# A change to a kernel

A Trainium2 kernel in Tile. Each change is traced through the code before it is run; then its result is given, and at the end why.

## The inputs

From the reference program:

~~~python
D_MODEL = 1024
BATCH = 1
SEQ = 512
DEPTH = 2
N_HEADS = 16
HEAD_DIM = D_MODEL // N_HEADS
HD = N_HEADS * HEAD_DIM
D_FF = ((8 * D_MODEL + 3 * 256 - 1) // (3 * 256)) * 256
PLE_DIM = 256
BLOCK_Q = 128
N_A = DEPTH // 2
N_B = DEPTH - N_A
EPS = 1e-6
kernel_name = 'yoco_stickbreak_fox_hybrid'
_drawn_inputs = setup_inputs
def setup_inputs(seed: int = 0) -> dict:
    key = jax.random.key(seed)
    ks = jax.random.split(key, 20)
    f32 = jnp.float32
    def w(k, shape, fan_in, extra=1.0):
        return jax.random.normal(k, shape, f32) * (fan_in ** -0.5) * extra
    def gain(k, shape):
        return 1.0 + 0.05 * jax.random.normal(k, shape, f32)
    res_scale = (2.0 * DEPTH) ** -0.5
    return {
        'x': jax.random.normal(ks[0], (BATCH, SEQ, D_MODEL), f32),
        'p': jax.random.normal(ks[1], (DEPTH, BATCH, SEQ, PLE_DIM), f32),
        'attn_norm_g': gain(ks[2], (DEPTH, D_MODEL)),
        'sb_w_qkv': w(ks[3], (N_A, D_MODEL, 3 * HD), D_MODEL),
        'sb_w_o': w(ks[4], (N_A, HD, D_MODEL), HD, res_scale),
        'shared_norm_g': gain(ks[5], (D_MODEL,)),
        'shared_w_kvf': w(ks[6], (D_MODEL, 2 * HD + N_HEADS), D_MODEL),
        'shared_b_f': 0.1 * jax.random.normal(ks[7], (N_HEADS,), f32),
        'shared_k_norm_g': gain(ks[8], (HEAD_DIM,)),
        'fox_w_q': w(ks[9], (N_B, D_MODEL, HD), D_MODEL),
        'fox_q_norm_g': gain(ks[10], (N_B, HEAD_DIM)),
        'fox_w_o': w(ks[11], (N_B, HD, D_MODEL), HD, res_scale),
        'ffn_norm_g': gain(ks[12], (DEPTH, D_MODEL)),
        'ffn_w_gu': w(ks[13], (DEPTH, D_MODEL, 2 * D_FF), D_MODEL),
        'ffn_w_d': w(ks[14], (DEPTH, D_FF, D_MODEL), D_FF, res_scale),
        'ple_norm_g': gain(ks[15], (DEPTH, D_MODEL)),
        'ple_w_gate': w(ks[16], (DEPTH, D_MODEL, D_MODEL), D_MODEL),
        'ple_w_proj': w(ks[17], (DEPTH, PLE_DIM, D_MODEL), PLE_DIM, res_scale),
    }
def setup_inputs(seed=0):
    import zlib
    import numpy as np
    out = dict(_drawn_inputs(seed))
    spreads = {}
    factors = {'attn_norm_g': 2.671,
     'shared_norm_g': 3.205,
     'shared_b_f': 5.806,
     'shared_k_norm_g': 8.0,
     'fox_q_norm_g': 6.839,
     'ple_norm_g': 8.0}
    for name, (base, spread) in spreads.items():
        noise = np.random.default_rng([zlib.crc32(name.encode()), seed]).standard_normal(out[name].shape)
        drawn = base * np.exp(spread * noise) if base else spread * noise
        out[name] = __import__('jax').numpy.asarray(drawn.astype(out[name].dtype))
    for name, factor in factors.items():
        out[name] = (out[name] * factor).astype(out[name].dtype)
    return out
~~~

## The kernel

This version passes the check below.

~~~python
from contextlib import ExitStack, nullcontext
import numpy as np
import concourse.bass as bass
import concourse.tile as tile
from concourse import mybir
from concourse.masks import make_identity
from concourse._compat import with_exitstack
F32 = mybir.dt.float32
F32R = mybir.dt.float32r
AF = mybir.ActivationFunctionType
ALU = mybir.AluOpType
PSUM = bass.MemoryType.PSUM
P = 128
S = 512
ND = 8
NF = 22
NH = 16
NP = 8
EPS = 1e-6
EXPLN = "natural_log_exp_and_others"
LASTS = [(0, 384), (384, 128)]
FULL = [(0, 512)]
G_ATTN = (0, 32)
G_FFN = (8, 40)
G_PLE = (16, 48)
G_SHARED = 24
C_KG, C_QG, C_BF = 56, 57, 58
NG = 60
WO_SPLIT = 4
I32 = mybir.dt.int32
BF16 = mybir.dt.bfloat16
def run(steps):
    while True:
        try:
            next(steps)
        except StopIteration as e:
            return e.value
class Filler:
    def __init__(self):
        self.queue = []
    def add(self, name, steps):
        self.queue.append((name, steps))
    def pump(self, n):
        while n > 0 and self.queue:
            try:
                next(self.queue[0][1])
                n -= 1
            except StopIteration:
                self.queue.pop(0)
                n -= 1
    def finish(self, name):
        while any(q[0] == name for q in self.queue):
            self.pump(1)
    def drain(self):
        while self.queue:
            self.pump(1)
@with_exitstack
def trunk(ctx, tc, xT, pT, small, wf, wall, out, dump=None):
    nc = tc.nc
    dump = dump or {}
    const = ctx.enter_context(tc.tile_pool(name="const", bufs=1))
    res = ctx.enter_context(tc.tile_pool(name="res", bufs=1))
    wpool = ctx.enter_context(tc.tile_pool(name="wpool", bufs=3))
    tp = ctx.enter_context(tc.tile_pool(name="tp", bufs=4))
    ppool = {}
    dpool = ctx.enter_context(tc.tile_pool(name="dpool", bufs=1, space=bass.MemoryType.DRAM))
    sm = const.tile([P, NG], F32, name="sm")
    nc.sync.dma_start(sm, small)
    h = []
    for k in range(ND):
        h.append(res.tile([P, S], F32, name=f"h{k}", tag=f"h{k}"))
    ident = const.tile([P, P], F32, name="ident")
    make_identity(nc, ident)
    identb = const.tile([P, P], BF16, name="identb")
    nc.vector.tensor_copy(identb, ident)
    masks = []
    for i, (op, fill) in enumerate(((ALU.is_gt, -1.0e30), (ALU.is_ge, 1.0e30))):
        mf = tp.tile([P, S], F32, name="mf", tag="ta")
        nc.gpsimd.memset(mf[:, :P], 0.0)
        nc.gpsimd.affine_select(out=mf[:, :P], in_=mf[:, :P], pattern=[[1, P]], compare_op=op,
                                fill=fill, base=0, channel_multiplier=-1)
        mb = const.tile([P, P], BF16, name=f"mask{i}")
        nc.vector.tensor_copy(mb, mf[:, :P])
        masks.append(mb)
    one = const.tile([P, 1], F32, name="one")
    nc.vector.memset(one, 1.0)
    gq8 = const.tile([P, 1], F32, name="gq8")
    nc.vector.tensor_scalar_mul(gq8, sm[:, C_QG:C_QG + 1], -0.125)
    def table(name):
        tc.keep_in_program_order(nc.scalar.preload_act_table_set(name))
    def minus(out, a, b):
        nc.vector.tensor_tensor(out, a, b.bitcast(F32), ALU.subtract)
    raws, units = {}, {}
    gains = {}
    state = {"unit": 0, "block": 0, "low": "vector"}
    NU = wall.shape[0]
    def fetch(u):
        raws[u] = wpool.tile([P, 1024], F32, name=f"raw{u}", tag="raw", bufs=2)
        nc.sync.dma_start(raws[u], wall[u])
    def load_unit(u):
        if u not in raws:
            fetch(u)
        raw = raws.pop(u)
        wh = wpool.tile([P, 1024], F32R, name=f"wh{u}", tag="wh", bufs=WBUFS)
        wl = wpool.tile([P, 1024], F32R, name=f"wl{u}", tag="wl", bufs=WBUFS)
        if u in gains:
            c0, nk = gains[u]
            n = 1024 // nk
            for k in range(nk):
                c, g = slice(k * n, (k + 1) * n), sm[:, c0 + k:c0 + k + 1]
                nc.scalar.activation(wh[:, c], raw[:, c], AF.Copy, scale=g)
                nc.vector.scalar_tensor_tensor(wl[:, c], raw[:, c], g, wh[:, c].bitcast(F32),
                                               ALU.mult, ALU.subtract)
        else:
            nc.scalar.copy(wh, raw)
            if state["low"] == "dma":
                nc.scalar.activation(wl, raw, AF.Copy, scale=-1.0)
                nc.gpsimd.dma_start(wl, wall[u], accum_op=ALU.add)
            else:
                minus(wl, raw, wh)
        units[u] = (wh, wl)
    def block(b, nb=1):
        u = b // 8
        while state["unit"] <= min(u + AHEAD, NU - 1):
            load_unit(state["unit"])
            state["unit"] += 1
        wh, wl = units[u]
        c = (b % 8) * P
        return wh[:, c:c + nb * P], wl[:, c:c + nb * P]
    def take(n):
        b = state["block"]
        state["block"] = b + n
        return b
    bh = [res.tile([P, ND, S], F32R, name=f"bh{i}", tag=f"bh{i}") for i in range(2)]
    bl = [res.tile([P, ND, S], F32R, name=f"bl{i}", tag=f"bl{i}") for i in range(2)]
    acc = res.tile([P, S], F32, name="acc")
    def emit_x(k, buf, gcol, square=True, c0=0, cn=S):
        c = slice(c0, c0 + cn)
        xh, xl, x = bh[buf][:, k, c], bl[buf][:, k, c], h[k][:, c]
        if gcol is None:
            nc.scalar.copy(xh, x)
            minus(xl, x, xh)
        else:
            g = sm[:, gcol + k:gcol + k + 1]
            nc.scalar.activation(xh, x, AF.Copy, scale=g)
            nc.vector.scalar_tensor_tensor(xl, x, g, xh.bitcast(F32), ALU.mult, ALU.subtract)
        if square:
            add_square(k, c0, cn)
    def add_square(k, c0=0, cn=S):
        c = slice(c0, c0 + cn)
        if k == 0:
            nc.scalar.activation(acc[:, c], h[k][:, c], AF.Square)
        else:
            sq = tp.tile([P, S], F32, name="sq", tag="ta")
            nc.scalar.activation(sq[:, :cn], h[k][:, c], AF.Square)
            nc.vector.tensor_tensor(acc[:, c], acc[:, c], sq[:, :cn], ALU.add)
    def newton(m, n, i):
        r = tp.tile([P, n], F32, name="r", tag=f"r{i}")
        u = tp.tile([P, n], F32, name="u", tag=f"u{i}")
        nc.vector.tensor_single_scalar(u.bitcast(I32), m.bitcast(I32), 1, op=ALU.arith_shift_right)
        nc.vector.tensor_scalar(r.bitcast(I32), u.bitcast(I32), -1.0, float(0x5F3759DF),
                                op0=ALU.mult, op1=ALU.add)
        for _ in range(3):
            nc.vector.tensor_tensor(u, r, r, ALU.mult)
            nc.vector.scalar_tensor_tensor(u, u, -0.5, m, ALU.mult, ALU.mult)
            nc.vector.scalar_tensor_tensor(r, u, 1.5, r, ALU.add, ALU.mult)
        return r
    def pin(mm, first):
        if first:
            tc.keep_in_program_order(mm)
    def norm_sums(pool=None, tag="d"):
        ps = (pool or ppool["d"]).tile([P, S], F32, name="ssq", tag=tag)
        for j in range(4):
            pin(nc.tensor.matmul(ps[:, j:j + 1], acc[:, j * P:(j + 1) * P], one, start=True, stop=True),
                j == 0)
        m = tp.tile([P, 4], F32, name="m", tag="m")
        nc.vector.tensor_scalar(m, ps[:, :4], 1.0 / 1024, EPS, op0=ALU.mult, op1=ALU.add)
        return m, newton(m, 4, 4)
    def norm_spread(r, pool, tag):
        pb = pool.tile([P, S], F32, name="pb", tag=tag)
        for j in range(4):
            pin(nc.tensor.matmul(pb[:, j * P:(j + 1) * P], r[:, j:j + 1].to_broadcast([P, P]), ident,
                                 start=True, stop=True), j == 0)
        rb = tp.tile([P, S], F32, name="rb", tag="rb", bufs=1)
        nc.scalar.copy(rb, pb)
        return rb
    def norm_bounce(r):
        row = dpool.tile([4, P], F32, name="row", tag="row", bufs=2)
        nc.sync.dma_start(row.rearrange("j p -> p j"), r)
        rb = tp.tile([P, S], F32, name="rb", tag="rb", bufs=1)
        nc.sync.dma_start(rb, row.rearrange("j p -> (j p)").unsqueeze(0).to_broadcast([P, S]))
        return rb
    def mm3(ps, wblk, xh, xl, first, last):
        wh, wl = wblk
        nc.tensor.matmul(ps, wh, xh, start=first, stop=False)
        nc.tensor.matmul(ps, wh, xl, start=False, stop=False)
        nc.tensor.matmul(ps, wl, xh, start=False, stop=last)
    def dense_steps(b0, xs, c0=0, cn=S):
        ps = ppool["d"].tile([P, S], F32, name="ps", tag="d")
        for i, (xh, xl) in enumerate(xs):
            mm3(ps[:, :cn], block(b0 + i), xh[:, c0:c0 + cn], xl[:, c0:c0 + cn],
                i == 0, i == len(xs) - 1)
            if i < len(xs) - 1:
                yield
        return ps
    def dense(*args):
        return run(dense_steps(*args))
    def operand(buf, ks=range(ND)):
        return [(bh[buf][:, k, :], bl[buf][:, k, :]) for k in ks]
    def grow(n, ps, c0=0, cn=S):
        nc.vector.tensor_tensor(h[n][:, c0:c0 + cn], h[n][:, c0:c0 + cn], ps[:, :cn], ALU.add)
    def ffn(layer, buf, g_next):
        last = layer == 1
        with tc.tile_pool(name=f"pf{layer}", bufs=8, space=PSUM, reuse_waits="tile") as ppool["d"], \
                tc.tile_pool(name=f"ffn{layer}", bufs=1, reuse_waits="tile") as fp, \
                tc.tile_pool(name=f"fft{layer}", bufs=2, reuse_waits="tile") as ft:
            NO = NF - ND
            eh = fp.tile([P, NO, S], F32R, name="eh")
            el = fp.tile([P, NO, S], F32R, name="el")
            acts = operand(1 - buf) + [(eh[:, f, :], el[:, f, :]) for f in range(NO)]
            xs = operand(buf)
            table("silu_and_others")
            rb = None
            waiting = []
            def gated():
                f, g, u = waiting.pop(0)
                s = ft.tile([P, S], F32, name="s", tag="s")
                nc.vector.tensor_tensor(s, g, rb, ALU.mult)
                nc.scalar.activation(s, s, AF.Silu)
                nc.vector.tensor_tensor(s, s, u, ALU.mult)
                nc.vector.tensor_tensor(s, s, rb, ALU.mult)
                ah, al = acts[f]
                nc.scalar.copy(ah, s)
                minus(al, s, ah)
            for f in range(NF):
                g = dense(take(8), xs)
                u = dense(take(8), xs)
                waiting.append((f, g, u))
                if f == 0:
                    m, r = norm_sums()
                elif f == 1:
                    rb = norm_bounce(r)
                    gated()
                    gated()
                else:
                    gated()
            table("sigmoid_and_others")
            pf = ft.tile([P, 2, S], F32, name="pf", tag="pf", bufs=1)
            ph = ft.tile([P, 2, S], F32R, name="ph", tag="ph", bufs=1)
            pl = ft.tile([P, 2, S], F32R, name="pl", tag="pl", bufs=1)
            nc.sync.dma_start(pf, pT[layer].rearrange("p (k s) -> p k s", k=2))
            nc.scalar.copy(ph, pf)
            minus(pl, pf, ph)
            for n in range(ND):
                grow(n, dense(take(NF), acts))
                emit_x(n, buf, G_PLE[layer])
            dumph(f"h_ffn{layer}")
            px = [(ph[:, k, :], pl[:, k, :]) for k in range(2)]
            tiles = [(n, 0, S) for n in range(ND)]
            tiles[-1:] = [(ND - 1, c0, cn) for c0, cn in LASTS]
            def gate():
                n, c0, cn, pp, pg = waiting.pop(0)
                s = ft.tile([P, S], F32, name="s", tag="s")
                nc.vector.tensor_tensor(s[:, :cn], pg[:, :cn], rb[:, c0:c0 + cn], ALU.mult)
                nc.scalar.activation(s[:, :cn], s[:, :cn], AF.Sigmoid)
                nc.vector.tensor_tensor(s[:, :cn], s[:, :cn], pp[:, :cn], ALU.mult)
                grow(n, s, c0, cn)
                if last:
                    nc.sync.dma_start(out[:, n * S + c0:n * S + c0 + cn], h[n][:, c0:c0 + cn])
                else:
                    emit_x(n, 1 - buf, g_next, True, c0, cn)
            blocks = [take(10) for n in range(ND)]
            for i, (n, c0, cn) in enumerate(tiles):
                if i == 0:
                    pp = dense(blocks[n], px, c0, cn)
                pg = dense(blocks[n] + 2, xs, c0, cn)
                if i > 0:
                    pp = dense(blocks[n], px, c0, cn)
                waiting.append((n, c0, cn, pp, pg))
                if i == 0:
                    m, r = norm_sums()
                elif i == 1:
                    rb = norm_bounce(r)
                    gate()
                    gate()
                else:
                    gate()
            dumph(f"h_ple{layer}")
    def dumph(name):
        if name in dump:
            for k in range(ND):
                nc.sync.dma_start(dump[name][:, k * S:(k + 1) * S], h[k])
    def attention(layer, buf):
        stick = layer == 0
        mask = masks[layer]
        xs = operand(buf)
        with tc.tile_pool(name=f"pa{layer}", bufs=1, space=PSUM, reuse_waits="tile") as pa, \
                tc.tile_pool(name=f"pz{layer}", bufs=ZB[layer], space=PSUM, reuse_waits="tile") as pz, \
                tc.tile_pool(name=f"pd{layer}", bufs=3, space=PSUM, reuse_waits="tile") as ppool["d"], \
                tc.tile_pool(name=f"at1{layer}", bufs=1, reuse_waits="tile") as a1, \
                tc.tile_pool(name=f"at2{layer}", bufs=2, reuse_waits="tile") as a2:
            w3h = a1.tile([P, 512], F32R, name="w3h")
            w3l = a1.tile([P, 512], F32R, name="w3l")
            w2h = a1.tile([P, 640], F32R, name="w2h")
            w2l = a1.tile([P, 640], F32R, name="w2l")
            w1h = a1.tile([P, 256], F32R, name="w1h")
            w1l = a1.tile([P, 256], F32R, name="w1l")
            nc.gpsimd.memset(w2h[:, 512:640].bitcast(F32), 0.0)
            nc.gpsimd.memset(w2l[:, 512:640].bitcast(F32), 0.0)
            vq = {}
            def by_token(xs, emit, halves=((0,), (1,))):
                b = take(16)
                for hs in halves:
                    pss = {t2: ppool["d"].tile([P, 2, 256], F32, name="psv", tag="d") for t2 in hs}
                    for k in range(ND):
                        wh, wl = block(b + 2 * k, 2)
                        for t2, ps in pss.items():
                            for st in range(2):
                                c = (t2 * 2 + st) * P
                                xh, xl = xs[k][0][:, c:c + P], xs[k][1][:, c:c + P]
                                first = k == 0 and st == 0
                                lastk = k == ND - 1 and st == 1
                                nc.tensor.matmul(ps[:, st], xh, wh, start=first, stop=False)
                                nc.tensor.matmul(ps[:, st], xh, wl, start=False, stop=False)
                                nc.tensor.matmul(ps[:, st], xl, wh, start=False, stop=lastk)
                        if k < ND - 1:
                            yield
                    for t2, ps in pss.items():
                        emit(t2 * 2, ps)
                    if hs[-1] == 0:
                        yield
            def value_tile(q):
                vq[q] = a2.tile([P, 4, 4, 2, 64], F32R, name="v", tag="v")
                return vq[q]
            def keep_values(v, r):
                def emit(t0, ps):
                    src = ps.rearrange("p s (a d) -> p s a d", a=4)
                    if r is None:
                        vh, vl = v[:, t0:t0 + 2, :, 0, :], v[:, t0:t0 + 2, :, 1, :]
                        nc.scalar.copy(vh, src)
                        minus(vl, src, vh)
                    else:
                        for st in range(2):
                            rc = r[:, t0 + st:t0 + st + 1]
                            vh, vl = v[:, t0 + st, :, 0, :], v[:, t0 + st, :, 1, :]
                            nc.scalar.activation(vh, src[:, st], AF.Copy, scale=rc)
                            nc.vector.scalar_tensor_tensor(vl, src[:, st], rc, vh.bitcast(F32),
                                                           ALU.mult, ALU.subtract)
                return emit
            def values(q, r):
                yield from by_token(xs, keep_values(value_tile(q), r))
            if stick:
                ys = operand(1 - buf)
                held = []
                run(by_token(ys, lambda t0, ps: held.append((t0, ps)), ((0, 1),)))
                m, r = norm_sums(pz, "z")
                keep = keep_values(value_tile(0), r)
                for t0, ps in held:
                    keep(t0, ps)
                v1 = by_token(ys, keep_values(value_tile(1), r))
                for _ in range(6):
                    next(v1)
                rb = norm_spread(r, pz, "z")
                run(v1)
                def normalise():
                    for k in range(ND):
                        y = tp.tile([P, S], F32, name="y", tag="ta")
                        nc.vector.scalar_tensor_tensor(
                            y, h[k], sm[:, G_ATTN[0] + k:G_ATTN[0] + k + 1], rb, ALU.mult, ALU.mult)
                        nc.scalar.copy(xs[k][0], y)
                        minus(xs[k][1], y, xs[k][0])
                        yield
                norm = normalise()
            oh, ol = bh[1 - buf], bl[1 - buf]
            if not stick:
                wfr = tp.tile([P, S], F32, name="wfr", tag="ta")
                nc.sync.dma_start(wfr[:, :P], wf)
                w3 = wfr[:, :P].rearrange("p (k n) -> p k n", k=8)
                nc.vector.tensor_tensor(
                    w3, w3, sm[:, G_SHARED:G_SHARED + 8].unsqueeze(2).to_broadcast([P, 8, 16]), ALU.mult)
                wfs = tp.tile([P, S], F32R, name="wfs", tag="ta")[:, :384].rearrange("p (k n) -> p k n", k=8)
                nc.gpsimd.memset(wfs.bitcast(F32), 0.0)
                nc.scalar.copy(wfs[:, :, :16], w3)
                minus(wfs[:, :, 32:48], w3, wfs[:, :, :16])
            def forget():
                fps = ppool["d"].tile([P, S], F32, name="fps", tag="d")
                for k in range(ND):
                    last = k == ND - 1
                    if not last:
                        nc.tensor.matmul(fps[:48], wfs[:, k, :], xs[k][0], start=k == 0, stop=False)
                    nc.tensor.matmul(fps[:16], wfs[:, k, :16], xs[k][1], start=False, stop=False)
                    if last:
                        nc.tensor.matmul(fps[:48], wfs[:, k, :], xs[k][0], start=False, stop=True)
                zf = tp.tile([P, S], F32, name="zf", tag="ta")
                nc.scalar.copy(zf[:16], fps[32:48])
                nc.vector.tensor_tensor(zf[:16], zf[:16], fps[:16], ALU.add)
                nc.vector.tensor_tensor(zf[:16], zf[:16], rb[:16], ALU.mult)
                nc.vector.tensor_scalar_add(zf[:16], zf[:16], sm[:16, C_BF:C_BF + 1])
                ef = tp.tile([P, S], F32, name="ef", tag="ta")
                nc.scalar.activation(ef[:16], zf[:16], AF.Abs)
                nc.scalar.activation(ef[:16], ef[:16], AF.Exp, scale=-1.0)
                nc.scalar.activation(ef[:16], ef[:16], AF.Ln, bias=1.0)
                nc.vector.scalar_tensor_tensor(zf[:16], zf[:16], 0.0, ef[:16], ALU.min, ALU.subtract)
                gex = tp.tile([P, S], F32, name="gex", tag="ta")[:16]
                nc.vector.tensor_tensor_scan(gex, zf[:16], zf[:16], 0.0, ALU.add, ALU.bypass)
                nc.vector.tensor_tensor(gex, zf[:16], gex, ALU.subtract)
                if "gex" in dump:
                    nc.sync.dma_start(dump["gex"], gex)
                gdram = dpool.tile([16, S], F32, name="gdram")
                nc.sync.dma_start(gdram, gex)
                return gdram
            dd = {}
            def put(p, qs, qsc, ks, ksc):
                qd = [a2.tile([P, S], F32R, name="qd", tag="qd", bufs=4) for _ in range(2)]
                kd = [a2.tile([P, S], F32R, name="kd", tag="kd", bufs=4) for _ in range(2)]
                ke = [a2.tile([P, S], F32R, name="ke", tag="ke", bufs=4) for _ in range(2)]
                mine = [slice(0, 64), slice(64, 128)]
                other = [slice(64, 128), slice(0, 64)]
                def sc(s, i):
                    return s if isinstance(s, float) else s[mine[i]]
                def split(hi, hp, lo, lp, x, scale):
                    for i in range(2):
                        nc.scalar.activation(hi[i][hp[i]], x[mine[i]], AF.Copy, scale=sc(scale, i))
                    for i in range(2):
                        nc.vector.scalar_tensor_tensor(lo[i][lp[i]], x[mine[i]], sc(scale, i),
                                                       hi[i][hp[i]].bitcast(F32), ALU.mult, ALU.subtract)
                def put_q(qs):
                    split(qd, mine, qd, other, qs, qsc)
                def put_k(ks):
                    split(ke, mine, kd, mine, ks, ksc)
                    for i in range(2):
                        for a, b in ((kd, ke), (ke, kd)):
                            nc.gpsimd.dma_start(a[i][other[i]].bitcast(F32), b[i][mine[i]].bitcast(F32))
                k = yield from ks
                put_k(k)
                yield
                q = yield from qs
                put_q(q)
                for i in range(2):
                    dd[2 * p + i] = (qd[i], kd[i], ke[i])
            def qk(p):
                kb, qb = take(8), take(8)
                yield from put(p, dense_steps(qb, xs), 0.125, dense_steps(kb, xs), 1.0)
            def raw_qk(p):
                kb, qb = take(8), take(8)
                def steps(b):
                    g = dense_steps(b, ys)
                    for i in range(ND):
                        try:
                            next(g)
                        except StopIteration as e:
                            ps = e.value
                        else:
                            if i % 4 == 2:
                                next(norm, None)
                            yield
                    t = tp.tile([P, S], F32, name="qk0", tag="ta")
                    nc.vector.tensor_tensor(t, ps, rb, ALU.mult)
                    next(norm, None)
                    return t
                yield from put(p, steps(qb), 0.125, steps(kb), 1.0)
                if p == RAW_PAIRS - 1:
                    run(norm)
            qn = {}
            tok = {"r": None}
            def group(g, before=None):
                for what in "qk":
                    t = a2.tile([P, 4, 256], F32, name="qn", tag="qn" + what, bufs=1)
                    qn[g, what] = t
                    def emit(t0, ps):
                        flat = ps.rearrange("p s (a d) -> p (s a) d", a=4)
                        sq = tp.tile([P, 8, 64], F32, name="sqn", tag="ta")
                        nc.scalar.activation(sq, flat, AF.Square)
                        mm = tp.tile([P, 8], F32, name="mm", tag="mm")
                        nc.vector.tensor_reduce(mm, sq, mybir.AxisListType.X, ALU.add)
                        m3 = mm.rearrange("p (s a) -> p s a", s=2)
                        nc.vector.scalar_tensor_tensor(
                            m3, m3, 1.0 / 64, tok["em"][:, t0:t0 + 2].unsqueeze(2).to_broadcast([P, 2, 4]),
                            ALU.mult, ALU.add)
                        r2 = tp.tile([P, 8], F32, name="r2", tag="r2")
                        u2 = tp.tile([P, 8], F32, name="u2", tag="u2")
                        nc.scalar.activation(r2, mm, AF.Ln)
                        nc.scalar.activation(r2, r2, AF.Exp, scale=-0.5)
                        nc.vector.tensor_tensor(u2, r2, r2, ALU.mult)
                        nc.vector.scalar_tensor_tensor(u2, u2, -0.5, mm, ALU.mult, ALU.mult)
                        nc.vector.scalar_tensor_tensor(r2, u2, 1.5, r2, ALU.add, ALU.mult)
                        nc.vector.tensor_tensor(
                            t[:, t0:t0 + 2].rearrange("p s (a d) -> p (s a) d", a=4), flat,
                            r2.unsqueeze(2).to_broadcast([P, 8, 64]), ALU.mult)
                    if what == "q" and before is not None:
                        held = []
                        yield from by_token(xs, lambda t0, ps: held.append((t0, ps)), ((0, 1),))
                        before()
                        for a in held:
                            emit(*a)
                    else:
                        yield from by_token(xs, emit)
                    if what == "q":
                        yield
            def expand(p):
                def turned(what):
                    def f():
                        ps = pz.tile([P, S], F32, name="qt", tag="n", bufs=1)
                        for st in range(4):
                            nc.tensor.transpose(ps[:, st * P:(st + 1) * P],
                                                qn[p // 2, what][:, st, (p % 2) * P:(p % 2 + 1) * P], ident)
                        return ps
                        yield
                    return f()
                yield from put(p, turned("q"), gq8, turned("k"), sm[:, C_KG:C_KG + 1])
            def scores(zt, c, n, d, j, s0):
                qd, kd, ke = d
                t = slice(j * P, (j + 1) * P)
                nc.tensor.matmul(zt[:, c:c + n], qd[:, t], ke[:, s0:s0 + n], start=True, stop=False)
                nc.tensor.matmul(zt[:, c:c + n], qd[:, t], kd[:, s0:s0 + n], start=False, stop=False)
                cm = c + j * P - s0
                nc.tensor.matmul(zt[:, cm:cm + P], identb, mask, start=False, stop=True)
            TILES = [[(0, 0, 512)], [(1, 0, 384)], [(2, 0, 256), (3, 256, 128)]]
            ww = {}
            def front(hd):
                d = dd.pop(hd)
                ws = {}
                if not stick:
                    gb = a2.tile([P, S], F32, name="gb", tag="gb")
                    nc.gpsimd.dma_start(gb, gdram[hd:hd + 1, :].to_broadcast([P, S]))
                for ti, segs in enumerate(TILES):
                    n = sum(sg[2] for sg in segs)
                    z = pz.tile([P, S], F32, name="z", tag="z")
                    if ti == 2:
                        scores(z, 128, 256, d, 3, 256)
                    scores(z, 0, segs[0][2], d, segs[0][0], segs[0][0] * P)
                    z = z[:, :n]
                    w = a2.tile([P, S], F32, name="w", tag="w", bufs=WB[layer])
                    if stick:
                        e = tp.tile([P, S], F32, name="e", tag="ta")
                        nc.scalar.activation(e[:, :n], z, AF.Sigmoid, scale=-1.0)
                        nc.scalar.activation(w[:, :n], z, AF.Sigmoid)
                        for j, c, m in segs:
                            nc.vector.tensor_tensor_scan(e[:, c:c + m], e[:, c:c + m], e[:, c:c + m], 1.0,
                                                         ALU.mult, ALU.bypass)
                            nc.vector.tensor_tensor(w[:, c + 1:c + m], w[:, c + 1:c + m],
                                                    e[:, c:c + m - 1], ALU.mult)
                    else:
                        mx = a2.tile([P, 4], F32, name="mx", tag="mx", bufs=4)
                        ns = len(segs)
                        for si, (j, c, m) in enumerate(segs):
                            nc.vector.tensor_tensor_reduce(
                                w[:, c:c + m], z[:, c:c + m], gb[:, j * P:], 1.0, 3.0e38,
                                ALU.add, ALU.min, mx[:, si:si + 1])
                        for si, (j, c, m) in enumerate(segs):
                            nc.scalar.activation(w[:, c:c + m], w[:, c:c + m], AF.Exp, scale=-1.0,
                                                 bias=mx[:, si:si + 1], accum_out=mx[:, 2 + si:3 + si])
                        nc.vector.reciprocal(mx[:, 2:2 + ns], mx[:, 2:2 + ns])
                        for si, (j, c, m) in enumerate(segs):
                            nc.scalar.activation(w[:, c:c + m], w[:, c:c + m], AF.Copy,
                                                 scale=mx[:, 2 + si:3 + si])
                    for j, c, m in segs:
                        ws[j] = (w, c)
                    if ti < 2:
                        yield
                ww[hd] = ws
            at = {}
            def back(hd):
                ws = ww.pop(hd)
                p, i = hd // 2, hd % 2
                if i == 0:
                    at[p] = a2.tile([P, S], F32, name="at", tag="at", bufs=1)
                po = pa.tile([P, S], F32, name="po", tag="v")
                v = vq[hd // 4]
                def blk(j, s):
                    w, c = ws[j]
                    return w[:, c + (s - j) * P:c + (s - j + 1) * P]
                groups = [
                    ([(j, 3) for j in range(4)], w3h, w3l, [(3, 0, 512)]),
                    ([(j, 2) for j in range(3)] + [(0, 0)], w2h, w2l, [(2, 0, 384), (0, 384, 256)]),
                    ([(0, 1), (1, 1)], w1h, w1l, [(1, 0, 256)]),
                ]
                def turn(gi):
                    blks, th, tl, uses = groups[gi]
                    n = len(blks) * P
                    pt = pa.tile([P, S], F32, name="pt", tag="t", bufs=TB[layer])
                    for bi, (j, s) in enumerate(blks):
                        nc.tensor.transpose(pt[:, bi * P:(bi + 1) * P], blk(j, s), ident)
                    nc.scalar.copy(th[:, :n], pt[:, :n])
                    minus(tl[:, :n], pt[:, :n], th[:, :n])
                def product(gi, low):
                    blks, th, tl, uses = groups[gi]
                    for s, c, m in uses:
                        vv = v[:, s, hd % 4].rearrange("p a d -> p (a d)")
                        nc.tensor.matmul(po[:, :m], vv, (tl if low else th)[:, c:c + m],
                                         start=gi == 0 and not low, stop=gi == 2 and low)
                turn(0)
                yield
                turn(1)
                yield
                product(0, False)
                yield
                turn(2)
                yield
                product(1, False)
                product(0, True)
                yield
                product(2, False)
                product(1, True)
                product(2, True)
                mine = slice(64 * i, 64 * i + 64)
                other = slice(64 - 64 * i, 128 - 64 * i)
                a = at[p]
                nc.scalar.copy(a[mine], po[other])
                nc.vector.tensor_tensor(a[mine], a[mine], po[mine], ALU.add)
                if i == 1:
                    nc.scalar.copy(oh[:, p, :], a)
                    minus(ol[:, p, :], a, oh[:, p, :])
            state["low"] = LOW[layer]
            fill = Filler()
            if stick:
                run(raw_qk(0))
            else:
                def sums():
                    m, tok["r"] = norm_sums()
                    tok["em"] = a1.tile([P, 4], F32, name="em")
                    nc.vector.tensor_scalar_mul(tok["em"], m, EPS)
                run(group(0, sums))
                rb = norm_bounce(tok["r"])
                run(expand(0))
                gdram = forget()
            for e in attn_order(layer)[3 if stick else 2:]:
                i = int(e[1:])
                fill.add(e, (raw_qk(i) if i < RAW_PAIRS else qk(i)) if e[0] == "p" else expand(i) if e[0] == "e" else
                         group(i) if e[0] == "g" else values(i, tok["r"]))
            def first_part():
                for n in range(ND):
                    ps = yield from dense_steps(take(WO_SPLIT), operand(1 - buf, range(WO_SPLIT)))
                    grow(n, ps)
                    yield
            run(front(0))
            with (tc.manual_schedule(engines={mybir.EngineType.PE}) if PIN[layer] else nullcontext()):
                for hd in range(NH):
                    if hd == 2 * WO_SPLIT:
                        fill.add("wo", first_part())
                    if hd + 1 < NH:
                        fill.finish(f"{'p' if stick else 'e'}{(hd + 1) // 2}")
                        f = front(hd + 1)
                    else:
                        f = iter(())
                    if hd % 4 == 0:
                        fill.finish(f"v{hd // 4}")
                    g = back(hd)
                    for what, n in STEPS[layer]:
                        next(f if what == "f" else g, None)
                        fill.pump(n)
                    run(g)
            fill.drain()
            state["low"] = "vector"
            if "o" in dump:
                nc.sync.dma_start(dump["o"].rearrange("p (k s) -> p k s", k=8), oh.bitcast(F32))
            late = operand(1 - buf, range(WO_SPLIT, NP))
            bs = [take(len(late)) for n in range(ND)]
            early = []
            for n in range(2):
                ps = ppool["d"].tile([P, S], F32, name="ps", tag="d")
                for i, (xh, xl) in enumerate(late[:-1]):
                    mm3(ps, block(bs[n] + i), xh, xl, i == 0, False)
                early.append(ps)
            for n in range(ND):
                if n < len(early):
                    ps = early[n]
                    mm3(ps, block(bs[n] + len(late) - 1), *late[-1], False, True)
                else:
                    ps = dense(bs[n], late)
                grow(n, ps)
                emit_x(n, buf, G_FFN[layer])
            dumph(f"h_att{layer}")
    for i, b in enumerate(unit_kinds(1)):
        if b is not None:
            gains[U_LAYER1 + i] = {"a0": (G_ATTN[1], 4), "a1": (G_ATTN[1] + 4, 4),
                                   "s0": (G_SHARED, 4), "s1": (G_SHARED + 4, 4)}[b]
    table("sigmoid_and_others")
    for k in range(ND):
        nc.sync.dma_start(h[k], xT[:, k * S:(k + 1) * S])
        if k in (0, 4):
            fetch(k // 4)
    for k in range(ND):
        emit_x(k, 1, G_ATTN[0], False)
        if k in (0, 4):
            load_unit(state["unit"])
            state["unit"] += 1
    for k in range(ND):
        add_square(k)
    attention(0, 0)
    ffn(0, 0, None)
    if "stop1" in dump:
        return
    table(EXPLN)
    attention(1, 1)
    ffn(1, 1, None)
AHEAD = 3
WBUFS = 4
LOW = ("vector", "vector")
ZB = (2, 1)
TB = (2, 2)
WB = (6, 4)
RAW_PAIRS = 2
PIN = (0, 0)
STEPS = [
    [("f", 1), ("f", 1), ("f", 2), ("g", 2), ("g", 1), ("g", 1), ("g", 1), ("g", 2), ("g", 1)],
    [("f", 1), ("f", 2), ("g", 2), ("f", 2), ("g", 1), ("g", 1), ("g", 1), ("g", 2), ("g", 2)],
]
def attn_order(layer):
    if layer == 0:
        return ["v0", "v1", "p0", "p1", "p2", "p3", "v2", "p4", "p5", "v3", "p6", "p7"]
    return ["g0", "e0", "v0", "e1", "g1", "e2", "v1", "e3", "g2", "e4", "v2", "e5", "g3", "e6", "v3", "e7"]
def unit_kinds(layer):
    r = []
    for e in attn_order(layer):
        r += {"v": ["s0", "s1"], "p": ["q", "k"], "g": ["a0", "a1", "s0", "s1"], "e": []}[e[0]]
    return r
U_ATT = 24 + 8
U_FFN = 44 + 22
U_PLE = 10
U_LAYER1 = U_ATT + U_FFN + U_PLE
def tiles(w):
    K, N = w.shape
    return w.reshape(K // P, P, N // P, P).transpose(0, 2, 1, 3)
def layout(i):
    f = {k: np.asarray(v) for k, v in i.items()}
    blocks = []
    def ntile(t, n):
        blocks.extend(t[k, n] for k in range(t.shape[0]))
    def attn(layer, wq, wk, wv, wo):
        tq, tk, tv, to = map(tiles, (wq, wk, wv, wo))
        for e in attn_order(layer):
            i = int(e[1:])
            for t in {"v": [tv], "g": [tq, tk]}.get(e[0], []):
                for k in range(ND):
                    blocks.extend((t[k, 2 * i], t[k, 2 * i + 1]))
            if e[0] == "p":
                ntile(tk, i)
                ntile(tq, i)
        for ks in (range(WO_SPLIT), range(WO_SPLIT, NP)):
            for n in range(ND):
                blocks.extend(to[k, n] for k in ks)
    for layer in range(2):
        if layer == 0:
            w = f["sb_w_qkv"][0]
            attn(0, w[:, :1024], w[:, 1024:2048], w[:, 2048:], f["sb_w_o"][0])
        else:
            w = f["shared_w_kvf"]
            attn(1, f["fox_w_q"][0], w[:, :1024], w[:, 1024:2048], f["fox_w_o"][0])
        tgu, td = tiles(f["ffn_w_gu"][layer]), tiles(f["ffn_w_d"][layer])
        for t in range(NF):
            ntile(tgu, t)
            ntile(tgu, NF + t)
        for n in range(ND):
            ntile(td, n)
        tg, tp = tiles(f["ple_w_gate"][layer]), tiles(f["ple_w_proj"][layer])
        for n in range(ND):
            ntile(tp, n)
            ntile(tg, n)
    wall = np.stack(blocks).reshape(-1, 8, P, P).transpose(0, 2, 1, 3).reshape(-1, P, 1024)
    def back(a, n):
        return a[::-1].T.reshape(n, P, S).transpose(1, 0, 2).reshape(P, n * S)
    def cols(g):
        return g.reshape(ND, P).T
    small = np.zeros((P, NG), np.float32)
    for l in range(2):
        for nm, c in (("attn_norm_g", G_ATTN), ("ffn_norm_g", G_FFN), ("ple_norm_g", G_PLE)):
            small[:, c[l]:c[l] + ND] = cols(f[nm][l])
    small[:, G_SHARED:G_SHARED + ND] = cols(f["shared_norm_g"])
    small[:, C_KG] = np.tile(f["shared_k_norm_g"], 2)
    small[:, C_QG] = np.tile(f["fox_q_norm_g"][0], 2)
    small[:NH, C_BF] = f["shared_b_f"]
    wfl = f["shared_w_kvf"][:, 2048:].reshape(ND, P, NH).transpose(1, 0, 2).reshape(P, ND * NH)
    c = np.ascontiguousarray
    return {
        "in_x_dram": c(back(f["x"][0], ND)),
        "in_p_dram": c(np.stack([back(f["p"][l, 0], 2) for l in range(2)])),
        "in_small_dram": small,
        "in_wf_dram": c(wfl),
        "in_w_dram": c(wall),
    }
def kernel(**inputs):
    import concourse.bacc as _bacc
    from concourse.bass_utils import run_bass_kernel_spmd as _run
    nc = _bacc.Bacc("TRN2", target_bir_lowering=False, num_devices=1)
    arrays = layout(inputs)
    args = [nc.dram_tensor(n, a.shape, mybir.dt.from_np(a.dtype), kind="ExternalInput").ap()
            for n, a in arrays.items()]
    o = nc.dram_tensor("out_0_dram", (P, ND * S), F32, kind="ExternalOutput").ap()
    with tile.TileContext(nc) as tc:
        trunk(tc, *args, o)
    r = _run(nc, [arrays], core_ids=[0])
    got = r.results[0]["out_0_dram"]
    return np.ascontiguousarray(
        got.reshape(P, ND, S).transpose(2, 1, 0).reshape(S, ND * P)[::-1])[None]
~~~

## The check

Each version is built for the chip and then run in the instruction-level simulator with its race detector on. The run must end, and the outputs must be finite and agree with the reference within bounds. A version can fail by a data race, a semaphore race, a deadlock, NaN or inf, wrong values, a read of memory that it has not written, or a refusal by the build. The simulator fills memory that was never written with NaN and refuses most reads of bytes that still belong to an earlier tile. Tile gives a tile its slot at its first write; tiles of one tag take their slots in the order in which the code first writes them, while other ready work may be reordered; a deadlock over slots is found when the kernel is built. The race detector takes semaphore waits and drains, with what follows from them, as order. Queue order serves between TensorE's matmuls and transposes, except in the row-tile case below; on another engine it does not order a compute instruction's write after an earlier compute instruction's read, whatever the distance. It also counts as data races, when nothing orders them, two engines on one PSUM bank and 32-partition quadrant, reads included; two matmuls from different row tiles of one tiling mode into one bank and quadrant; and two Pool instructions in which different Q7 cores both read or both write the same 16 partitions, the cores being counted from each operand's start partition. A wait on an engine's compute instruction covers its earlier compute instructions. Most reads of SBUF or PSUM bytes last written under another tensor's name are refused, padding included.

## Change 1, to the kernel above

~~~diff
--- before.py
+++ after.py
@@ -308,6 +308,7 @@
             nc.gpsimd.memset(w2h[:, 512:640].bitcast(F32), 0.0)
             nc.gpsimd.memset(w2l[:, 512:640].bitcast(F32), 0.0)
             vq = {}
+            tok = {}
             def by_token(xs, emit, halves=((0,), (1,))):
                 b = take(16)
                 for hs in halves:
@@ -335,42 +336,31 @@
             def keep_values(v, r):
                 def emit(t0, ps):
                     src = ps.rearrange("p s (a d) -> p s a d", a=4)
-                    if r is None:
-                        vh, vl = v[:, t0:t0 + 2, :, 0, :], v[:, t0:t0 + 2, :, 1, :]
-                        nc.scalar.copy(vh, src)
-                        minus(vl, src, vh)
-                    else:
-                        for st in range(2):
-                            rc = r[:, t0 + st:t0 + st + 1]
-                            vh, vl = v[:, t0 + st, :, 0, :], v[:, t0 + st, :, 1, :]
-                            nc.scalar.activation(vh, src[:, st], AF.Copy, scale=rc)
-                            nc.vector.scalar_tensor_tensor(vl, src[:, st], rc, vh.bitcast(F32),
-                                                           ALU.mult, ALU.subtract)
+                    for st in range(2):
+                        rc = r[:, t0 + st:t0 + st + 1]
+                        vh, vl = v[:, t0 + st, :, 0, :], v[:, t0 + st, :, 1, :]
+                        nc.scalar.activation(vh, src[:, st], AF.Copy, scale=rc)
+                        nc.vector.scalar_tensor_tensor(vl, src[:, st], rc, vh.bitcast(F32),
+                                                       ALU.mult, ALU.subtract)
                 return emit
             def values(q, r):
                 yield from by_token(xs, keep_values(value_tile(q), r))
             if stick:
-                ys = operand(1 - buf)
                 held = []
-                run(by_token(ys, lambda t0, ps: held.append((t0, ps)), ((0, 1),)))
+                run(by_token(xs, lambda t0, ps: held.append((t0, ps)), ((0, 1),)))
                 m, r = norm_sums(pz, "z")
+                tok["r"] = r
+                for sign in (1, -1):
+                    tok[sign] = a1.tile([P, 4], F32, name=f"rq{sign + 1}")
+                    nc.vector.tensor_scalar_mul(tok[sign], r, sign * 0.125)
                 keep = keep_values(value_tile(0), r)
                 for t0, ps in held:
                     keep(t0, ps)
-                v1 = by_token(ys, keep_values(value_tile(1), r))
+                v1 = by_token(xs, keep_values(value_tile(1), r))
                 for _ in range(6):
                     next(v1)
                 rb = norm_spread(r, pz, "z")
                 run(v1)
-                def normalise():
-                    for k in range(ND):
-                        y = tp.tile([P, S], F32, name="y", tag="ta")
-                        nc.vector.scalar_tensor_tensor(
-                            y, h[k], sm[:, G_ATTN[0] + k:G_ATTN[0] + k + 1], rb, ALU.mult, ALU.mult)
-                        nc.scalar.copy(xs[k][0], y)
-                        minus(xs[k][1], y, xs[k][0])
-                        yield
-                norm = normalise()
             oh, ol = bh[1 - buf], bl[1 - buf]
             if not stick:
                 wfr = tp.tile([P, S], F32, name="wfr", tag="ta")
@@ -394,7 +384,7 @@
                 zf = tp.tile([P, S], F32, name="zf", tag="ta")
                 nc.scalar.copy(zf[:16], fps[32:48])
                 nc.vector.tensor_tensor(zf[:16], zf[:16], fps[:16], ALU.add)
-                nc.vector.tensor_tensor(zf[:16], zf[:16], rb[:16], ALU.mult)
+                nc.vector.tensor_tensor(zf[:16], zf[:16], tok["rb"][:16], ALU.mult)
                 nc.vector.tensor_scalar_add(zf[:16], zf[:16], sm[:16, C_BF:C_BF + 1])
                 ef = tp.tile([P, S], F32, name="ef", tag="ta")
                 nc.scalar.activation(ef[:16], zf[:16], AF.Abs)
@@ -407,7 +397,7 @@
                 if "gex" in dump:
                     nc.sync.dma_start(dump["gex"], gex)
                 gdram = dpool.tile([16, S], F32, name="gdram")
-                nc.sync.dma_start(gdram, gex)
+                nc.gpsimd.dma_start(gdram, gex)
                 return gdram
             dd = {}
             def put(p, qs, qsc, ks, ksc):
@@ -440,29 +430,13 @@
                     dd[2 * p + i] = (qd[i], kd[i], ke[i])
             def qk(p):
                 kb, qb = take(8), take(8)
-                yield from put(p, dense_steps(qb, xs), 0.125, dense_steps(kb, xs), 1.0)
-            def raw_qk(p):
-                kb, qb = take(8), take(8)
-                def steps(b):
-                    g = dense_steps(b, ys)
-                    for i in range(ND):
-                        try:
-                            next(g)
-                        except StopIteration as e:
-                            ps = e.value
-                        else:
-                            if i % 4 == 2:
-                                next(norm, None)
-                            yield
-                    t = tp.tile([P, S], F32, name="qk0", tag="ta")
+                def keys():
+                    ps = yield from dense_steps(kb, xs)
+                    t = tp.tile([P, S], F32, name="kr", tag="ta")
                     nc.vector.tensor_tensor(t, ps, rb, ALU.mult)
-                    next(norm, None)
                     return t
-                yield from put(p, steps(qb), 0.125, steps(kb), 1.0)
-                if p == RAW_PAIRS - 1:
-                    run(norm)
+                yield from put(p, dense_steps(qb, xs), 1.0, keys(), 1.0)
             qn = {}
-            tok = {"r": None}
             def group(g, before=None):
                 for what in "qk":
                     t = a2.tile([P, 4, 256], F32, name="qn", tag="qn" + what, bufs=1)
@@ -533,8 +507,10 @@
                     w = a2.tile([P, S], F32, name="w", tag="w", bufs=WB[layer])
                     if stick:
                         e = tp.tile([P, S], F32, name="e", tag="ta")
-                        nc.scalar.activation(e[:, :n], z, AF.Sigmoid, scale=-1.0)
-                        nc.scalar.activation(w[:, :n], z, AF.Sigmoid)
+                        for out, sign in ((e, -1), (w, 1)):
+                            for j, c, m in segs:
+                                nc.scalar.activation(out[:, c:c + m], z[:, c:c + m], AF.Sigmoid,
+                                                     scale=tok[sign][:, j:j + 1])
                         for j, c, m in segs:
                             nc.vector.tensor_tensor_scan(e[:, c:c + m], e[:, c:c + m], e[:, c:c + m], 1.0,
                                                          ALU.mult, ALU.bypass)
@@ -614,19 +590,20 @@
             state["low"] = LOW[layer]
             fill = Filler()
             if stick:
-                run(raw_qk(0))
+                run(qk(0))
             else:
                 def sums():
-                    m, tok["r"] = norm_sums()
+                    m, tok["r"] = norm_sums(pz, "z")
                     tok["em"] = a1.tile([P, 4], F32, name="em")
                     nc.vector.tensor_scalar_mul(tok["em"], m, EPS)
+                    tok["rb"] = norm_bounce(tok["r"])
+                    tok["g"] = forget()
                 run(group(0, sums))
-                rb = norm_bounce(tok["r"])
+                gdram = tok["g"]
                 run(expand(0))
-                gdram = forget()
             for e in attn_order(layer)[3 if stick else 2:]:
                 i = int(e[1:])
-                fill.add(e, (raw_qk(i) if i < RAW_PAIRS else qk(i)) if e[0] == "p" else expand(i) if e[0] == "e" else
+                fill.add(e, qk(i) if e[0] == "p" else expand(i) if e[0] == "e" else
                          group(i) if e[0] == "g" else values(i, tok["r"]))
             def first_part():
                 for n in range(ND):
@@ -657,7 +634,7 @@
             late = operand(1 - buf, range(WO_SPLIT, NP))
             bs = [take(len(late)) for n in range(ND)]
             early = []
-            for n in range(2):
+            for n in range(3):
                 ps = ppool["d"].tile([P, S], F32, name="ps", tag="d")
                 for i, (xh, xl) in enumerate(late[:-1]):
                     mm3(ps, block(bs[n] + i), xh, xl, i == 0, False)
@@ -681,7 +658,7 @@
         if k in (0, 4):
             fetch(k // 4)
     for k in range(ND):
-        emit_x(k, 1, G_ATTN[0], False)
+        emit_x(k, 0, G_ATTN[0], False)
         if k in (0, 4):
             load_unit(state["unit"])
             state["unit"] += 1
@@ -700,7 +677,6 @@
 ZB = (2, 1)
 TB = (2, 2)
 WB = (6, 4)
-RAW_PAIRS = 2
 PIN = (0, 0)
 STEPS = [
     [("f", 1), ("f", 1), ("f", 2), ("g", 2), ("g", 1), ("g", 1), ("g", 1), ("g", 2), ("g", 1)],
~~~

### Trace

1. Hunks, in order.
 - `tok = {}` moves to the top of `attention`.
 - `keep_values` loses its `r is None` branch.
 - The stick prologue reads `xs` instead of `ys`. It stores `tok["r"]` and makes two `a1` tiles [P,4], `rq2` and `rq0`. `normalise` goes.
 - `forget` reads `tok["rb"][:16]`, and the store to `gdram` moves to the gpsimd queue.
 - `raw_qk` goes. `qk` multiplies keys by `rb` into a `ta` tile and passes q with scale 1.0.
 - `front` makes its sigmoids per segment with a pointer scale.
 - Layer 1's `sums` uses PSUM tag `z`, then does the bounce and `forget` inside `before()`.
 - `early` grows from 2 to 3 tiles of tag `d`.
 - `emit_x` at the start writes buffer 0 instead of 1. `RAW_PAIRS` goes.

2. Buffers in layer 0. `attention(0, 0)` has `xs = operand(0)`, and `emit_x(k, 0, G_ATTN[0], False)` writes bh[0] and bl[0] for k = 0..7 before the call. `oh, ol` are bh[1], bl[1], now unwritten until `back`. Could they be read early? `first_part` is added at hd = 8, after heads 0..7 have written pairs 0..3. `late` reads pairs 4..7 after `fill.drain()` and head 15. Each pair writes all 128 partitions through `oh[:, p, :]`. The final `emit_x(n, buf, G_FFN…)` overwrites bh[0] after its last projection reads, and Tile makes that write wait. Closed.

3. Algebra. bh[0] now holds x·g without the token factor for the whole of layer 0. v0 and v1 are scaled by `r`. v2 and v3 come through `values(i, tok["r"])`, and `tok["r"] = r` is set before the fill loop, so the removed None branch has no caller. Keys get `rb` along columns, which are tokens: `norm_spread` puts token j·128+c in column j·128+c. Queries stay raw, so z[t,s] lacks r[t]/8.
 `front` applies `scale=tok[sign][:, j:j+1]`. Row p of z for segment j is token j·128+p, since `qd[:, t]` is the stationary operand. `r[p, j]` is that same token, from `acc[:, j*P:(j+1)*P]` in `norm_sums`. Trips: (0,0,512) uses column 0, (1,0,384) column 1, (2,0,256) and (3,256,128) columns 2 and 3. Sign −1 gives sigmoid(−z) in `e`, +1 gives sigmoid(z) in `w`.

4. Is the mask harmed by scaling after it is added? Mask 0 is −1e30; r/8 is positive and near 0.1, so the scaled value is about −1e29. It is finite, and the sigmoids give 0 and 1 as before. Leaving 0.125 out of q shifts both halves of the split equally, so relative precision holds. The segments cover columns 0..n completely, so the scan reads only written bytes. `out` in the loop is local to `front`, while `ffn` sees trunk's `out`. Closed.

5. Operands. The sigmoid's scale is a [128,1] SBUF pointer with PSUM input, which the Trainium skill allows for ScalarE. In `keys`, `tensor_tensor(t, ps, rb)` has one PSUM input. `split` then takes `ke[i][mine]` and `x[mine]` on the same partitions for k; for q, x is in PSUM, so only one SBUF input remains. `rq2` and `rq0` have distinct names, hence distinct tags, and live all through the layer.

6. Lifetimes. `rb` has one slot; it is now read until p7's keys, and the next `rb` is made in `ffn(0)`, after those reads in program order. `r` is in tag `r4` with 4 slots, and the next three `newton` calls take other slots. `kr` shares `ta` (4 slots) with `e`; it is written and consumed by `put_k` with no yield between. No reader waits for a later `ta` tile. `keys` yields as often as `dense_steps`, and `take` order is unchanged (k then q), matching `layout`.

7. Space. The only new tags are two [P,4] tiles in layer 0. Layer 0 holds about 12 KiB of `w`, against layer 1's 8 KiB of `w` plus 8 KiB of `qn` and 4 KiB of `gb`. The larger layer gains nothing, so no limit moves.

8. Layer 1 `sums`. `held` keeps two `d` banks, `norm_sums(pz, "z")` takes the single `z` bank, and `fps` takes the third `d` bank. The banks are v 1, t 2, z 1, n 1, d 3, in all 8. Does anything in `forget` need a held bank freed? Its matmuls read `wfs` and `xs`, both written earlier. `tok["rb"]` is written by `norm_bounce` one line before `forget()`. `front(0)`'s z comes after the read of `ps[:, :4]`. Then `emit` reads the held banks, with `em` written already. `ta` order: wfr, wfs, zf, ef, gex; gex takes wfr's slot, whose readers were the split instructions. Closed.

9. `gdram` store on gpsimd: F32 to F32 [16,512], a plain DMA. The `gb` loads read it on the same queue. The Trainium skill warns that two DMAs of one queue are unordered without the completion semaphore. Here both name the tile `gdram`, so Tile tracks the dependency and emits the wait. `gdram = tok["g"]` binds before `front(0)`.

10. `early` with three. Late blocks in layer 0 start at 192 + 32 = 224, unit 28. bs[0] = 224 and bs[1] = 228 lie in unit 28, bs[2] = 232 in unit 29. So `block(232)` calls for unit 32, which needs the fourth slot back: unit 28's. But blocks 227 and 231 of unit 28 are read only later, by the closing `mm3`. Is this a cycle? The copy into `wh32` waits for the matmuls on 227 and 231. Those need `late[-1]` (written by `back(15)`), units already loaded, and the banks `early[0]` and `early[1]`. The matmuls between them (232..234) use unit 29, loaded already. Nothing on that path needs `wh32`, nor any ACT or DVE work emitted after it except `grow` and `emit_x`, which follow the matmuls rather than feed them. The slot is given at first write and release depends on all accessors, so 227 cannot read overwritten bytes either.

11. Three `d` banks for `early`. All three stay open until n = 0, 1, 2 close them; `dense` for n = 3 takes the first, freed by `grow(0)`. Each group has its own bank, so its start flag clears no other group's bits. The last trip of fill has drained, so its `d` tiles have all their readers emitted earlier. Closed.

12. Names. `ys`, `norm`, `raw_qk` and `RAW_PAIRS` have no remaining users. `rb` is used by `qk` only in layer 0, where it is bound. `tok["r"]` is set in both layers before the fill loop.

13. Weighing. No step left a fault. The riskiest new access is unit 32's load against the late readers of unit 28; it closes because `mm3(ps, block(bs[n] + len(late) - 1), *late[-1], False, True)` needs nothing that waits on unit 32. The forecast is a pass, with the remaining doubt on slot scheduling there.

Verdict before the run: it passes the check (chance of passing: 88 in 100).

### Result

The version passed the check.

## Why change 1 passed

A near version deadlocked:

~~~text
DeadlockException: Deadlock detected!
Tile rq_329 (needed by I-330, InstTensorScalarPtr from kernel.py::355) is waiting for a slot of tag 'rq' (without tag= or offset=, a tile's tag is its name) of pool 'at10' (bufs=1); all of that tag's slots are held by rq_327.
Tile z_568 (needed by I-569, InstMatmult from kernel.py::488) is waiting for a slot of tag 'z' (without tag= or offset=, a tile's tag is its name) of pool 'pz0' (bufs=2); all of that tag's slots are held by z_548, z_558.
Tile ps_938 (needed by I-945, InstMatmult from kernel.py::195) is waiting for a slot of tag 'd' of pool 'pd0' (bufs=3); all of that tag's slots are held by ps_601, ps_751, ps_840.
[cut]
~~~

From that version to this one:

~~~diff
--- before.py
+++ after.py
@@ -352,5 +352,5 @@
                 tok["r"] = r
                 for sign in (1, -1):
-                    tok[sign] = a1.tile([P, 4], F32, name="rq")
+                    tok[sign] = a1.tile([P, 4], F32, name=f"rq{sign + 1}")
                     nc.vector.tensor_scalar_mul(tok[sign], r, sign * 0.125)
                 keep = keep_values(value_tile(0), r)
~~~

The place where it could most easily have broken is the pair of query scales. `tok[1]` and `tok[-1]` both stay in use through the layer: in each tile `front` reads `tok[-1]` for `e` and `tok[1]` for `w`. In pool `at10` (bufs=1) they need separate slots, and `name=f"rq{sign + 1}"` gives tags `rq2` and `rq0`.

The near version named both `rq`. By its message a tile's tag is then its name, and `rq_329` waits for the one slot, held by `rq_327`. By the code, the first, `tok[1]`, is released only after its last `w` sigmoid. Each `z` slot is freed only once both sigmoids have read it, and the `e` sigmoid needs the tile that has no slot. So `z_568` waits on `z_548` and `z_558`, and later `w` sigmoids never come to release `rq_327`. The message prints these waits; the closing edge through the sigmoids is read from the code. The stuck `d` tile `ps_938` likely follows from it.

The rule is from the message and from how Tile frees slots: same tag, shared `bufs` slots, release after all accessors. The near version stops at the build, so no program reaches a chip. The pass is a simulator pass; a chip was not run.

The trace in hindsight. Step 5 decided it: distinct names, hence distinct tags, living all through the layer. Its closing line is exactly the one the near version lacks, though step 13 ranked unit 32's load as riskier.

Step 3 is false in "for the whole of layer 0": bh[0] keeps x·g only until `emit_x(n, buf, G_FFN[layer])` at the end of the attention, as step 2 itself records.

Recounted and sound: 8 PSUM banks in layer 1; block 224 in unit 28, block 232 in unit 29, with loads up to unit 32; 12 KiB of `w` in layer 0.

The pass settles step 13's doubt about slot scheduling for unit 32's load at the build. No step rested on left-out lines.

To carry over. When a change creates tiles in a Python loop and keeps them all for later reads, check that each has its own tag, or that the tag's bufs covers the number live together; with bufs=1 a shared name can deadlock at the build.
